# A change to a kernel

A Trainium2 kernel in raw Bass. Each change is traced through the code before it is run; then its result is given, and at the end why.

## The inputs

From the reference program:

~~~python
D_MODEL = 1024
BATCH = 1
SEQ = 256
DEPTH = 2
CHUNK = 64
N_A_LAYERS = DEPTH // 2
N_B_LAYERS = DEPTH - N_A_LAYERS
HEAD_DIM = 64
N_HEADS_A = D_MODEL // HEAD_DIM
N_HEADS_B = D_MODEL // HEAD_DIM
N_KV_HEADS_B = 4
GROUP_B = N_HEADS_B // N_KV_HEADS_B
WINDOW = 128
WINDOW_CHUNKS = WINDOW // CHUNK
Q_BLOCK = 128
D_FF = 2816
RMS_EPS = 1e-6
MACARON_WEIGHT = 0.5
N_NORMS = 6
kernel_name = "yoco_fox_swa_sink_macaron"
_drawn_inputs = setup_inputs
def setup_inputs(seed: int = 0) -> dict:
    key = jax.random.key(seed)
    ks = jax.random.split(key, 16)
    D, F = D_MODEL, D_FF
    hd_a = N_HEADS_A * HEAD_DIM
    hd_b = N_HEADS_B * HEAD_DIM
    kv_b = N_KV_HEADS_B * HEAD_DIM
    nrm = lambda k, shape, fan_in: jax.random.normal(k, shape, jnp.float32) * fan_in ** -0.5
    return {
        "x": jax.random.normal(ks[0], (BATCH, SEQ, D), jnp.float32),
        "ffn_w_gate": nrm(ks[1], (DEPTH, 2, D, F), D),
        "ffn_w_up": nrm(ks[2], (DEPTH, 2, D, F), D),
        "ffn_w_down": nrm(ks[3], (DEPTH, 2, F, D), F),
        "norm_g": 1.0 + 0.05 * jax.random.normal(ks[4], (DEPTH, N_NORMS, D), jnp.float32),
        "a_w_in": nrm(ks[5], (N_A_LAYERS, D, 3 * hd_a + N_HEADS_A), D),
        "a_b_f": jax.random.uniform(ks[6], (N_A_LAYERS, N_HEADS_A), jnp.float32, 1.0, 6.0),
        "a_w_o": nrm(ks[7], (N_A_LAYERS, hd_a, D), hd_a),
        "kv_norm_g": 1.0 + 0.05 * jax.random.normal(ks[8], (D,), jnp.float32),
        "b_w_kv": nrm(ks[9], (D, 2 * kv_b), D),
        "b_w_q": nrm(ks[10], (N_B_LAYERS, D, hd_b), D),
        "b_sinks": 0.5 * jax.random.normal(ks[11], (N_B_LAYERS, N_HEADS_B), jnp.float32),
        "b_w_o": nrm(ks[12], (N_B_LAYERS, hd_b, D), hd_b),
    }
def setup_inputs(seed=0):
    import zlib
    import numpy as np
    out = dict(_drawn_inputs(seed))
    spreads = {}
    factors = {}
    for name, (base, spread) in spreads.items():
        noise = np.random.default_rng([zlib.crc32(name.encode()), seed]).standard_normal(out[name].shape)
        drawn = base * np.exp(spread * noise) if base else spread * noise
        out[name] = __import__('jax').numpy.asarray(drawn.astype(out[name].dtype))
    for name, factor in factors.items():
        out[name] = (out[name] * factor).astype(out[name].dtype)
    return out
~~~

## The kernel

This version passes the check below. Parts that the changes do not touch are left out, as marked.

~~~python
from contextlib import ExitStack
import numpy as np
import concourse.bass as bass
from concourse import mybir
F32 = mybir.dt.float32
F32R = mybir.dt.float32r
ALU = mybir.AluOpType
ACT = mybir.ActivationFunctionType
AX = mybir.AxisListType
P = 128
NB = 2
D = 1024
# ... lines 13 to 16 left out
DH = 64
H = D // DH
PAIRS = H // 2
KVH = 4
COLS = 512
RING = 3
# ... lines 23 to 27 left out
GAINS = 3
GU = (0, 1)
HT = 2
Y = 4
SC = (0, 1)
PTB = (2, 3)
OT = 4
CB = 6
V0_BANKS = (2, 3)
Q1_BANKS = (6, 7)
ROWS = (5, 7)
def constants():
    k, s = np.arange(P)[:, None], np.arange(P)[None, :]
    ident = np.eye(P)
    tri = k <= s
    diag = np.where(s <= k, 0.0, MASKED)
    causal = np.concatenate([diag, np.zeros((P, P)), diag], 1)
    q0, q1, keys = k, k + P, np.arange(2 * P)[None, :]
    def band(q, key):
        near = (key // 64 <= q // 64) & (key // 64 >= q // 64 - 1)
        return np.where(near, np.abs(q - key), FAR)
    dist = np.concatenate([band(q0, keys[:, :P]), band(q1, keys)], 1)
    return np.concatenate([ident, tri, np.ones((P, P)), causal, dist], 1).astype(np.float32)
def trunk(nc, x_in, w_gate, w_up, w_down, norm_g, a_w_in, a_b_f, a_w_o, kv_norm_g, b_w_kv, b_w_q,
          b_sinks, b_w_o, tables, out):
    ctx = ExitStack()
    with ctx:
# ... lines 55 to 58 left out
        w_raw = sb("w_raw", [P, RING, 4, COLS])
        w_hi = sb("w_hi", [P, RING, 4, COLS], F32R)
        w_lo = sb("w_lo", [P, RING, 4, COLS], F32R)
# ... lines 62 to 71 left out
        zeros = sb("zeros", [P, COLS], F32R)
        rows = sb("rows", [P, NB, COLS])
        silu = rows[:, 0, :].rearrange("p (t f) -> p t f", t=NB)
        hid = rows[:, 1, :].rearrange("p (t f) -> p t f", t=NB)
        v_rows = sb("v_rows", [P, NB, D])
# ... lines 77 to 100 left out
        r_x = sb("r_x", [P, NB])
# ... lines 102 to 108 left out
        ps = ctx.enter_context(nc.psum_tensor("ps", [P, 8, 512], F32))
        raw_landed = [sem(f"raw_landed{i}") for i in range(RING)]
        hi_ready, lo_ready, unit_used = sem("hi_ready"), sem("lo_ready"), sem("unit_used")
        hi_half_ready, lo_half_ready = sem("hi_half_ready"), sem("lo_half_ready")
# ... lines 113 to 117 left out
        pool_step, dve_step, act_step = sem("pool_step"), sem("dve_step"), sem("act_step")
# ... lines 119 to 121 left out
        xt_hi_ready, xt_ready = sem("xt_hi_ready"), sem("xt_ready")
# ... lines 123 to 135 left out
        N_FFN, N_FOX, N_KV, N_SWA = 3 * STEPS, 16, 2, 8
        U_FFN0 = 0
        U_FOX = U_FFN0 + N_FFN
        U_FFN1 = U_FOX + N_FOX
        U_KV = U_FFN1 + N_FFN
        U_FFN2 = U_KV + N_KV
# ... lines 142 to 144 left out
        QK = [0, 4, 6, 10]
        V = [2, 8]
        F_OUT, S_OUT = 12, 4
        ROW_ORDER = ["qk0", "v0", "qk1", "qk2", "v1", "qk3", "kv", "q0", "q1"]
        TURN_ORDER = ["qk0", "qk1", "qk2", "qk3", "kv", "q0", "q1"]
        FFN_PREP = [0, 2, 4, 6]
        P_FOX, P_KV, P_SWA = 1, 3, 5
# ... lines 152 to 156 left out
        BOUNDARY = {1: 0, 2: 1, 3: 2, 5: 3, 6: 4}
        SUBLAYERS = len(POST)
        WEIGHT = [4.0, 1.0, 4.0, 4.0, 1.0, 4.0]
        QS = 2 * NB
        def made(order, name):
            return order.index(name) + 1
        def ot_bank(pair):
            last = pair % PAIRS - (PAIRS - 2)
            return OT if last < 0 else SC[last]
        def looped(i):
            return not isinstance(i, int)
        block = ctx.enter_context(nc.Block())
        @block.sync
        def _(sp):
            def load_gain(m):
                before = m - GAINS
                if before >= 0 and before in PRE:
                    sp.wait_ge(xg_ready, QS * (PRE.index(before) + 1))
                elif before >= 0:
                    sp.wait_ge(x_ready, QS * (POST.index(before) + 1))
# ... lines 177 to 179 left out
            def load(u, pieces, i=0):
                if u >= RING or looped(i):
                    sp.wait_ge(lo_ready, u - RING + 1 + 3 * i)
                for dst, src in pieces:
                    sp.dma_start(dst, src).then_inc(raw_landed[u % RING], 16)
            def columns(u, w, cols, half):
                width = COLS // len(cols)
                load(u, [(w_raw[:, u % RING, :, n * width:(n + 1) * width],
                          w[half * 4 * P:(half + 1) * 4 * P, col:col + width].rearrange("(k p) n -> p k n", p=P))
                         for n, col in enumerate(cols)])
            def gate_up(u, l, j, half, step, i=0):
                rws = slice(half * 4 * P, (half + 1) * 4 * P)
                cols = bass.ds(step * FC, FC)
                load(u, [(w_raw[:, u % RING, :, n * FC:(n + 1) * FC],
                          w[l, j, rws, cols].rearrange("(k p) f -> p k f", p=P))
                         for n, w in enumerate((w_gate, w_up))], i)
            def down(u, l, j, step, i=0):
                load(u, [(w_raw[:, u % RING, 2 * n:2 * n + 2, :].rearrange("p a b -> p (a b)"),
# ... lines 198 to 216 left out
            def output_projection(u, w):
                for n in range(4):
                    col = COLS * (1 - n % 2)
                    columns(u + n, w, [col, col + COLS // 2], n // 2)
# ... lines 221 to 223 left out
            fox_units = sorted([(QK[g], [g * 2 * P, D + g * 2 * P]) for g in range(4)]
                               + [(V[g], [2 * D + g * COLS, 2 * D + g * COLS + COLS // 2]) for g in range(2)])
            for u, cols in fox_units:
                for half in range(2):
                    columns(U_FOX + u + half, a_w_in[0], cols, half)
# ... lines 229 to 231 left out
            output_projection(U_FOX + F_OUT, a_w_o[0])
            ffn(1, [5, 6, 7])
            for half in range(2):
                columns(U_KV + half, b_w_kv, [0, COLS // 2], half)
            ffn(2, [8, 9])
            for n in range(4):
                columns(U_SWA + n, b_w_q[0], [(n // 2) * COLS, (n // 2) * COLS + COLS // 2], n % 2)
# ... lines 239 to 242 left out
            for t in range(NB):
                for half in range(2):
                    cols = slice(half * COLS, (half + 1) * COLS)
                    sp.wait_ge(x_ready, QS * (SUBLAYERS - 1) + 2 * t + half + 1)
                    sp.dma_start(out[0, t * P:(t + 1) * P, cols], x[:, t, cols]).then_inc(out_done, 16)
            sp.wait_ge(out_done, 16 * QS)
        @block.gpsimd
        def _(pool):
# ... lines 251 to 255 left out
            def reciprocal_rms(sums_of, dst, ready, n):
                t = n % NB
                chained(sums_of(r_tmp[:, n % 2, t:t + 1]))
                nc.gpsimd.tensor_tensor(dst[:, t:t + 1], r_tmp[:, n % 2, t:t + 1], half_power[:, :],
                                        ALU.pow).then_inc(ready, 1)
            def rms_y(b, t):
                pool.wait_ge(sq_y_ready, QS * b + 2 * t + 2)
                reciprocal_rms(lambda dst: nc.gpsimd.tensor_scalar(dst, ss_y[:, t, 0:1], ss_y[:, t, 1:2],
                                                                   WEIGHT[b] * EPS, ALU.add, ALU.add),
                               r_y, r_y_ready, NB * b + t)
            def rms_x(version, t):
                pool.wait_ge(sq_x_ready, NB * version + t + 1)
                reciprocal_rms(lambda dst: nc.gpsimd.tensor_scalar(dst, ss_x[:, t:t + 1], 1.0 / D, EPS, ALU.mult,
                                                                   ALU.add),
                               r_x, r_x_ready, NB * version + t)
# ... lines 271 to 280 left out
        def _(act):
# ... lines 282 to 287 left out
            def split(u, i=0):
                act.wait_ge(raw_landed[u % RING], DMAS * 16 * (u // RING + 1) + DMAS * 16 * i)
                if u >= RING or looped(i):
                    act.wait_ge(unit_used, u - RING + 1 + 3 * i)
                nc.scalar.activation(w_hi[:, u % RING], w_raw[:, u % RING], ACT.Copy).then_inc(hi_ready, 1)
            def split_in_halves(u):
                act.wait_ge(raw_landed[u], DMAS * 16)
                nc.scalar.activation(w_hi[:, u, 0:2], w_raw[:, u, 0:2], ACT.Copy).then_inc(hi_half_ready, 1)
                nc.scalar.activation(w_hi[:, u, 2:4], w_raw[:, u, 2:4], ACT.Copy).then_inc(hi_ready, 1)
            squared = []
            def square(src, dst, ready, value, scale=1.0):
                if squared:
                    act.wait_ge(*squared[-1])
                squared.append((ready, value))
                nc.scalar.activation(squares[:, 0:src.shape[-1]], src, ACT.Square, scale=scale,
                                     accum_out=dst).then_inc(ready, 1)
            def square_y(b, t, half):
                square(ps[:, Y + 2 * t + half, :], ss_y[:, t, half:half + 1], sq_y_ready,
                       QS * b + 2 * t + half + 1, scale=float(np.sqrt(WEIGHT[b] / D)))
            def square_x(version):
                for t in range(NB):
                    if version == 0:
                        act.wait_ge(x_landed[t], 16)
                    else:
                        act.wait_ge(x_ready, QS * (version - 1) + 2 * t + 2)
                    square(x[:, t, :], ss_x[:, t:t + 1], sq_x_ready, NB * version + t + 1)
            def xt_part(k, t, half):
                n = 2 * t + half
                act.wait_ge(xt_raw, QS * k + n + 1)
                nc.scalar.activation(xt_hi[:, k % 2, 4 * half:4 * half + 4, t * P:(t + 1) * P],
                                     ps[:, n, :].rearrange("p (c t) -> p c t", t=P),
                                     ACT.Copy).then_inc(xt_hi_ready, 1)
            def boundary(b, last_unit, k):
# ... lines 321 to 323 left out
                if k is not None:
                    split(last_unit + 2)
                    xt_part(k, 0, 0)
                act.wait_ge(unit_used, last_unit + 1)
                square_y(b, 1, 0)
                if k is not None:
                    xt_part(k, 0, 1)
                square_y(b, 1, 1)
                if k is not None:
                    split(last_unit + 3)
                    xt_part(k, 1, 0)
                    xt_part(k, 1, 1)
                    square_x(VERSION[k])
            def silu_step(f, u, n, i=0, first=False):
                for t in range(NB):
                    if t == 0:
                        act.wait_ge(gu0_ready, n + 1 + i)
                    else:
                        act.wait_ge(unit_used, u + 1 + 3 * i)
# ... lines 343 to 346 left out
                    nc.scalar.activation(silu[:, t, :], ps[:, GU[t], 0:FC], ACT.Silu,
                                         scale=r_x[:, t:t + 1]).then_inc(silu_ready, 1)
            def ht_part(n, i=0, dst=ht_hi):
                act.wait_ge(ht_raw, n + 1 + i)
                nc.scalar.activation(dst[:, :, :], ps[:, HT, :].rearrange("p (c t) -> p c t", c=2),
                                     ACT.Copy).then_inc(ht_hi_ready, 1)
            def ffn(f):
# ... lines 354 to 366 left out
                if f < 3:
                    split(u + 33)
                ht_part(n + STEPS - 1, dst=ht_last_hi)
            def rows_out(last_unit, dst, bank=ROWS[0]):
                act.wait_ge(unit_used, last_unit + 1)
                act.wait_ge(r_x_ready, NB * VERSION[P_FOX if last_unit < U_FFN1 else P_SWA] + NB)
                nc.scalar.activation(dst, ps[:, bank, :], ACT.Copy, scale=r_x[:, 0:1]).then_inc(rows_act, 1)
            def heads_out(name, dst, scale):
                act.wait_ge(rows_t, made(TURN_ORDER, name))
                nc.scalar.activation(dst, ps[:, ROWS[0], :].rearrange("p (c t) -> p c t", c=2), ACT.Copy,
                                     scale=scale).then_inc(heads_act, 1)
            def exps(pair):
                b, s, windowed = pair % 2, pair % 3, pair >= PAIRS
                act.wait_ge(neg_mx_ready, pair + 1)
                for j in range(2):
                    for t, cols in enumerate((slice(0, P), slice(P, SEG))):
                        last = nc.scalar.activation(probs[:, s, j, cols], probs[:, s, j, cols], ACT.Exp,
                                                    bias=neg_mx[:, b, j, t:t + 1], accum_out=sums[:, b, j, t:t + 1])
                if windowed:
                    last = nc.scalar.activation(sink_e[:, b], sink_d[:, b], ACT.Exp)
                last.then_inc(exp_ready, 1)
            def probs_t_out(pair):
                act.wait_ge(pt_raw, pair + 1)
                if pair >= 2:
                    act.wait_ge(ot_raw, pair - 1)
                for j in range(2):
                    last = nc.scalar.activation(probs_t[:, pair % 2, j, :], ps[:, PTB[j], 0:SEG], ACT.Copy)
                last.then_inc(pt_ready, 1)
            def ot_part(pair):
                act.wait_ge(ot_raw, pair + 1)
                nc.scalar.activation(xt_hi[:, 0, pair % PAIRS, :], ps[:, ot_bank(pair), 0:NB * P], ACT.Copy)\
                  .then_inc(ot_hi_ready, 1)
            def qk_rows_out(g):
                rows_out(U_FOX + QK[g] + 1, rows[:, 0, :])
            def q_out(g):
                heads_out(f"qk{g}", q_t[:, 2 * g:2 * g + 2, :], DH ** -0.5)
            act.wait_ge(pool_step, 1)
            load_table(ACT.Silu)
            xt_part(0, 0, 0)
            xt_part(0, 0, 1)
            split_in_halves(0)
            xt_part(0, 1, 0)
            xt_part(0, 1, 1)
            split_in_halves(1)
# ... lines 411 to 418 left out
            U = U_FOX
            act.wait_ge(small_landed, 48)
            act.wait_ge(zeros_ready, 3)
            nc.scalar.activation(wf_hi[:, :, 0:H], wf_raw[:, :, :], ACT.Copy).then_inc(wf_hi_ready, 1)
            boundary(0, U - 1, P_FOX)
# ... lines 424 to 426 left out
            nc.scalar.activation(f_rows[:, :], ps[0:H, 0, 0:NB * P], ACT.Copy).then_inc(f_rows_ready, 1)
# ... lines 428 to 435 left out
            nc.scalar.activation(c_t[:, :], ps[0:H, 1, 0:NB * P], ACT.Copy)
            nc.scalar.activation(c_tok[:, :, :], ps[:, 1, NB * P:NB * P + NB * H].rearrange("p (t h) -> p t h", h=H),
                                 ACT.Copy).then_inc(c_ready, 1)
            load_table(ACT.Exp)
            rows_out(U + V[0] + 1, v_rows[:, 0, 0:COLS], bank=V0_BANKS[0])
# ... lines 441 to 464 left out
            rows_out(U + V[1] + 1, v_rows[:, 0, COLS:D])
# ... lines 466 to 485 left out
            boundary(2, U_KV - 1, P_KV)
            xt_part(4, 0, 0)
            xt_part(4, 0, 1)
            split(U_FFN2 + 1)
            act.wait_ge(unit_used, U_KV + 2)
            act.wait_ge(r_x_ready, NB * VERSION[P_KV] + NB)
            for twin in range(2):
                nc.scalar.activation(rows[:, 0, :].rearrange("p (h s d) -> p h s d", s=2, d=DH)[:, :, twin, :],
                                     ps[:, ROWS[0], 0:KVH * DH].rearrange("p (h d) -> p h d", d=DH), ACT.Copy,
                                     scale=r_x[:, 0:1])
            nc.scalar.activation(v_rows[:, 0, 0:KVH * DH], ps[:, ROWS[0], KVH * DH:COLS], ACT.Copy,
                                 scale=r_x[:, 0:1]).then_inc(rows_act, 1)
            xt_part(4, 1, 0)
            xt_part(4, 1, 1)
            split(U_FFN2 + 2)
            heads_out("kv", k_t[:, 0:2, :], 1.0)
            ffn(2)
            U = U_SWA
            boundary(3, U - 1, P_SWA)
            load_table(ACT.Exp)
            rows_out(U + 1, rows[:, 0, :])
            split(U + 3)
            heads_out("q0", q_t[:, 0:2, :], DH ** -0.5)
            split(U + 4)
            exps(PAIRS)
            split(U + 5)
            exps(PAIRS + 1)
            for pair in range(PAIRS, 2 * PAIRS):
                probs_t_out(pair)
                if pair == PAIRS + 1:
                    heads_out("q1", q_t[:, 4:6, :], DH ** -0.5)
# ... lines 517 to 520 left out
                if pair == PAIRS:
                    rows_out(U + 3, rows[:, 0, :], bank=Q1_BANKS[0])
# ... lines 523 to 533 left out
        def _(dve):
            steps = [0]
            def chained(ins):
                steps[0] += 1
                ins.then_inc(dve_step, 1)
                dve.wait_ge(dve_step, steps[0])
            def split(u, i=0):
# ... lines 541 to 552 stand in the diff
            def pregain(k, t, half):
                cols = slice(half * COLS, (half + 1) * COLS)
                nc.vector.tensor_tensor(xg[:, t, cols], x[:, t, cols], gain(PRE[k], half), ALU.mult)\
                  .then_inc(xg_ready, 1)
            def output_times_gain(b, t, half):
                dve.wait_ge(sq_y_ready, QS * b + 2 * t + half + 1)
                steps[0] += 1
                nc.vector.tensor_tensor(xg[:, t, half * COLS:(half + 1) * COLS], ps[:, Y + 2 * t + half, :],
                                        gain(POST[b], half), ALU.mult).then_inc(dve_step, 1)
                return steps[0]
            def residual(b, t, half, step):
                cols = slice(half * COLS, (half + 1) * COLS)
# ... lines 565 to 568 left out
            def next_gain(b, k, t, half):
                dve.wait_ge(x_ready, QS * b + 2 * t + half + 1)
                pregain(k, t, half)
            def xt_part(k, t, half):
                n = 2 * t + half
                dve.wait_ge(xt_hi_ready, QS * k + n + 1)
                cols = (slice(None), k % 2, slice(4 * half, 4 * half + 4), slice(t * P, (t + 1) * P))
                nc.vector.tensor_tensor(xt_lo[cols], ps[:, n, :].rearrange("p (c t) -> p c t", t=P),
                                        xt_hi[cols].bitcast(F32), ALU.subtract).then_inc(xt_ready, 1)
            def boundary(b, last_unit, k):
                scaled = [output_times_gain(b, 0, half) for half in range(2)]
                for half in range(2):
                    residual(b, 0, half, scaled[half])
                    next_gain(b, k, 0, half)
# ... lines 583 to 594 stand in the diff
                for t in range(NB):
                    dve.wait_ge(silu_ready, NB * n + t + 1 + NB * i)
                    if n > 0 or looped(i):
                        dve.wait_ge(ht_raw, n + i)
                    nc.vector.scalar_tensor_tensor(out=hid[:, t, :], in0=ps[:, GU[t], FC:2 * FC],
                                                   scalar=r_x[:, t:t + 1], in1=silu[:, t, :], op0=ALU.mult,
                                                   op1=ALU.mult).then_inc(hid_ready, 1)
            def ht_part(n, i=0, hi=ht_hi, lo=ht_lo):
                dve.wait_ge(ht_hi_ready, n + 1 + i)
                nc.vector.tensor_tensor(lo[:, :, :], ps[:, HT, :].rearrange("p (c t) -> p c t", c=2),
                                        hi[:, :, :].bitcast(F32), ALU.subtract).then_inc(ht_ready, 1)
# ... lines 606 to 619 left out
                ht_part(n + STEPS - 1, hi=ht_last_hi, lo=ht_last_lo)
                if f < 3:
                    split(u + 33)
            def rows_out(last_unit, dst, bank=ROWS[1]):
                dve.wait_ge(unit_used, last_unit + 1)
                dve.wait_ge(r_x_ready, NB * VERSION[P_FOX if last_unit < U_FFN1 else P_SWA] + NB)
                nc.vector.tensor_scalar(dst, ps[:, bank, :], r_x[:, 1:2], None, ALU.mult).then_inc(rows_dve, 1)
            def heads_out(name, dst, scale):
                dve.wait_ge(rows_t, made(TURN_ORDER, name))
                nc.vector.tensor_scalar(dst, ps[:, ROWS[1], :].rearrange("p (c t) -> p c t", c=2), scale, None,
                                        ALU.mult).then_inc(heads_dve, 1)
            def logits(pair):
                p, b, s, windowed = pair % PAIRS, pair % 2, pair % 3, pair >= PAIRS
                if not windowed:
                    dve.wait_ge(cb_raw, p + 1)
                    spread = ps[:, CB, :].rearrange("p (h s) -> p h s", h=2)
                    for cols, src in ((slice(0, P), slice(0, P)), (slice(P, SEG), slice(0, 2 * P))):
                        width = cols.stop - cols.start
                        last = nc.vector.scalar_tensor_tensor(
# ... lines 639 to 645 left out
                for j in range(2):
# ... lines 647 to 651 left out
                    else:
                        for t, cols in enumerate((slice(0, P), slice(P, SEG))):
# ... lines 654 to 660 left out
                if windowed:
                    sink = sinks[:, 2 * p:2 * p + 2].unsqueeze(2).to_broadcast([P, 2, NB])
                    chained(nc.vector.tensor_tensor(mx[:, b], mx[:, b], sink, ALU.max))
                    nc.vector.tensor_tensor(sink_d[:, b], sink, mx[:, b], ALU.subtract)
                nc.vector.tensor_scalar(neg_mx[:, b], mx[:, b], -1.0, None, ALU.mult).then_inc(neg_mx_ready, 1)
            def normalise(pair):
# ... lines 667 to 671 left out
                for j in range(2):
                    for t, cols in enumerate((slice(0, P), slice(P, SEG))):
                        last = nc.vector.tensor_scalar(probs[:, s, j, cols], probs[:, s, j, cols],
                                                       recip[:, b, j, t:t + 1], None, ALU.mult)
                last.then_inc(probs_ready, 1)
            def ot_part(pair):
                dve.wait_ge(ot_hi_ready, pair + 1)
                nc.vector.tensor_tensor(xt_lo[:, 0, pair % PAIRS, :], ps[:, ot_bank(pair), 0:NB * P],
                                        xt_hi[:, 0, pair % PAIRS, :].bitcast(F32), ALU.subtract).then_inc(ot_ready, 1)
            def qk_rows_out(g):
                rows_out(U_FOX + QK[g] + 1, rows[:, 1, :])
            def k_out(g):
                heads_out(f"qk{g}", k_t[:, 2 * g:2 * g + 2, :], 1.0)
            for t in range(NB):
                dve.wait_ge(x_landed[t], 16)
                for half in range(2):
                    pregain(0, t, half)
# ... lines 689 to 698 stand in the diff
            dve.wait_ge(wf_hi_ready, 1)
            dve.wait_ge(table_landed, 16)
            nc.vector.tensor_tensor(wf_lo[:, :, 0:H], wf_raw[:, :, :], wf_hi[:, :, 0:H].bitcast(F32),
                                    ALU.subtract).then_inc(wf_ready, 1)
            boundary(0, U - 1, P_FOX)
            split(U + 2)
# ... lines 705 to 709 left out
            for t in range(NB):
                last = nc.vector.scalar_tensor_tensor(out=fz[:, 0, t, :], in0=f_tok[:, t, :], scalar=r_x[:, t:t + 1],
# ... lines 712 to 718 left out
            nc.vector.tensor_tensor(logf[:, :, :], fz[:, 0], fz[:, 3], ALU.subtract).then_inc(logf_ready, 1)
            split(U + 5)
            rows_out(U + V[0] + 1, v_rows[:, 1, 0:COLS], bank=V0_BANKS[1])
# ... lines 722 to 745 left out
            rows_out(U + V[1] + 1, v_rows[:, 1, COLS:D])
# ... lines 747 to 766 left out
            boundary(2, U_KV - 1, P_KV)
            for half in range(2):
                dve.wait_ge(xt_raw, QS * P_KV + 2)
                pregain(4, 0, half)
            split(U_FFN2)
            xt_part(4, 0, 0)
            xt_part(4, 0, 1)
            for half in range(2):
                dve.wait_ge(xt_raw, QS * P_KV + 4)
                pregain(4, 1, half)
            split(U_FFN2 + 1)
            dve.wait_ge(unit_used, U_KV + 2)
            dve.wait_ge(r_x_ready, NB * VERSION[P_KV] + NB)
            for twin in range(2):
                nc.vector.tensor_scalar(rows[:, 1, :].rearrange("p (h s d) -> p h s d", s=2, d=DH)[:, :, twin, :],
                                        ps[:, ROWS[1], 0:KVH * DH].rearrange("p (h d) -> p h d", d=DH), r_x[:, 1:2],
                                        None, ALU.mult)
            nc.vector.tensor_scalar(v_rows[:, 1, 0:KVH * DH], ps[:, ROWS[1], KVH * DH:COLS], r_x[:, 1:2], None,
                                    ALU.mult).then_inc(rows_dve, 1)
            xt_part(4, 1, 0)
            xt_part(4, 1, 1)
            split(U_FFN2 + 2)
            heads_out("kv", k_t[:, 2:4, :], 1.0)
            ffn(2)
            U = U_SWA
            boundary(3, U - 1, P_SWA)
            split(U + 2)
            rows_out(U + 1, rows[:, 1, :])
            heads_out("q0", q_t[:, 2:4, :], DH ** -0.5)
            logits(PAIRS)
            split(U + 3)
            normalise(PAIRS)
            logits(PAIRS + 1)
            logits(PAIRS + 2)
            for pair in range(PAIRS, 2 * PAIRS):
                if pair == PAIRS + 1:
                    rows_out(U + 3, rows[:, 1, :], bank=Q1_BANKS[1])
# ... lines 804 to 811 left out
                if pair == PAIRS + 1:
                    heads_out("q1", q_t[:, 6:8, :], DH ** -0.5)
# ... lines 814 to 824 left out
            for t in range(NB):
                scaled = [output_times_gain(5, t, half) for half in range(2)]
                for half in range(2):
                    residual(5, t, half, scaled[half])
        @block.tensor
        def _(pe):
            def transpose_x(k, t, half):
                pe.wait_ge(xg_ready, QS * k + 2 * t + half + 1)
                for c in range(4):
                    last = nc.tensor.transpose(ps[:, 2 * t + half, c * P:(c + 1) * P],
                                               xg[:, t, (4 * half + c) * P:(4 * half + c + 1) * P], ident)
                last.then_inc(xt_raw, 1)
            def half_unit(u, t, parity, half, bank, chunks=range(4)):
                slot = u % RING
                for k in chunks:
                    left = (slice(None), parity, 4 * half + k, slice(t * P, (t + 1) * P))
                    start, stop = half == 0 and k == 0, half == 1 and k == 3
                    nc.tensor.matmul(ps[:, bank, :], xt_hi[left], w_hi[:, slot, k, :], start=start, stop=False)
                    nc.tensor.matmul(ps[:, bank, :], xt_hi[left], w_lo[:, slot, k, :], start=False, stop=False)
                    last = nc.tensor.matmul(ps[:, bank, :], xt_lo[left], w_hi[:, slot, k, :], start=False, stop=stop)
                return last
            def unit(u, parity, half, banks, block0_done=None, i=0):
                pe.wait_ge(lo_ready, u + 1 + 3 * i)
                last = half_unit(u, 0, parity, half, banks[0])
                if block0_done is not None:
                    last.then_inc(block0_done, 1)
                half_unit(u, 1, parity, half, banks[1]).then_inc(unit_used, 1)
            def block0_of_first_units(k, u, parity, bank):
                for half in range(2):
                    transpose_x(k, 0, half)
                pe.wait_ge(xt_ready, QS * k + 1)
                pe.wait_ge(lo_ready, u + 1)
                half_unit(u, 0, parity, 0, bank)
# ... lines 858 to 894 stand in the diff
                half_unit(U_KV + 1, 1, 1, 1, ROWS[1]).then_inc(unit_used, 1)
                pe.wait_ge(xt_ready, QS * (k + 1) + 1)
                pe.wait_ge(lo_ready, u + 1)
                half_unit(u, 0, 0, 0, GU[0])
                pe.wait_ge(xt_ready, QS * (k + 1) + 2)
                pe.wait_ge(lo_ready, u + 2)
                half_unit(u + 1, 0, 0, 1, GU[0], range(2))
                transpose_x(k + 1, 1, 0)
                transpose_x(k + 1, 1, 1)
                half_unit(u + 1, 0, 0, 1, GU[0], range(2, 4)).then_inc(gu0_ready, 1)
                for half in range(2):
                    pe.wait_ge(xt_ready, QS * (k + 1) + half + 3)
                    half_unit(u + half, 1, 0, half, GU[1]).then_inc(unit_used, 1)
                turn("kv")
                heads_done("kv")
            def clear_y():
                for bank in range(Y, Y + 4):
                    nc.tensor.matmul(ps[:, bank, :], zeros[:, 0:P], zeros[:, :], start=True, stop=False,
# ... lines 913 to 920 left out
            def down_part(u, t, c, hi=ht_hi, lo=ht_lo, stop=False):
                slot, tokens = u % RING, slice(t * P, (t + 1) * P)
                for left, w in ((hi, w_hi), (hi, w_lo), (lo, w_hi)):
# ... lines 924 to 928 left out
            def down(u, n, i=0):
                pe.wait_ge(ht_ready, n + 1 + i)
                pe.wait_ge(lo_ready, u + 1 + 3 * i)
# ... lines 932 to 934 left out
                last.then_inc(unit_used, 1)
            def ffn(f):
# ... lines 937 to 939 left out
                else:
                    first_units(k, u, 0, GU, block0_done=gu0_ready)
# ... lines 942 to 952 left out
                pe.wait_ge(lo_ready, u + 32)
# ... lines 954 to 958 left out
                pe.wait_ge(lo_ready, u + 33)
                down_part(u + 32, 0, 0, ht_last_hi, ht_last_lo)
                down_part(u + 32, 0, 1, ht_last_hi, ht_last_lo, stop=True).then_inc(y0_ready, 1)
                down_part(u + 31, 1, 1).then_inc(unit_used, 1)
                down_part(u + 32, 1, 0, ht_last_hi, ht_last_lo)
                down_part(u + 32, 1, 1, ht_last_hi, ht_last_lo, stop=True).then_inc(unit_used, 1)
            def rows_done(name):
                pe.wait_ge(rows_act, made(ROW_ORDER, name))
                pe.wait_ge(rows_dve, made(ROW_ORDER, name))
            def heads_done(name):
                pe.wait_ge(heads_act, made(TURN_ORDER, name))
                pe.wait_ge(heads_dve, made(TURN_ORDER, name))
            def turn(name):
                rows_done(name)
                for c in range(4):
                    for t in range(NB):
                        at = ((c % 2) * 2 + t) * P
                        last = nc.tensor.transpose(ps[:, ROWS[c // 2], at:at + P], rows[:, t, c * P:(c + 1) * P],
                                                   ident)
                last.then_inc(rows_t, 1)
            def forget_gates():
                pe.wait_ge(wf_ready, 1)
                for c in range(DC):
                    for left, right in ((wf_hi, xt_hi), (wf_hi, xt_lo), (wf_lo, xt_hi)):
                        last = nc.tensor.matmul(ps[:, 0, 0:NB * P], left[:, c, :], right[:, P_FOX % 2, c, :],
                                                start=c == 0 and left is wf_hi and right is xt_hi,
# ... lines 985 to 1000 left out
            def scores(pair):
# ... lines 1002 to 1015 left out
                for j in range(2):
                    heads = slice(j * DH, (j + 1) * DH)
# ... lines 1018 to 1021 left out
            def transpose_probs(pair):
# ... lines 1023 to 1025 left out
                for j in range(2):
                    for n in range(3):
                        last = nc.tensor.transpose(ps[:, PTB[j], n * P:(n + 1) * P],
                                                   probs[:, pair % 3, j, n * P:(n + 1) * P], ident)
                last.then_inc(pt_raw, 1)
            def values(pair):
# ... lines 1032 to 1037 left out
                for j in range(2):
                    h = (2 * p + j) // 4 if pair >= PAIRS else 2 * p + j
                    v = v_rows[:, :, h * DH:(h + 1) * DH]
                    o = ps[j * DH:(j + 1) * DH, ot_bank(pair), 0:NB * P]
# ... lines 1042 to 1045 left out
            def out_part(u, n, t, pairs_done, chunks=range(4)):
                pe.wait_ge(lo_ready, u + n + 1)
                last = PAIRS - 2 if n == 1 and t == 0 else 4 * (n // 2) + chunks[-1] + 1
                pe.wait_ge(ot_ready, pairs_done + last)
                return half_unit(u + n, t, 0, n // 2, Y + 2 * t + 1 - n % 2, chunks)
            def output_rest(u, pairs_done, done=0):
# ... lines 1052 to 1054 left out
                out_part(u, 2, 0, pairs_done, range(3, 4))
                out_part(u, 3, 0, pairs_done, range(3, 4)).then_inc(y0_ready, 1)
                out_part(u, 2, 1, pairs_done, range(done, 4)).then_inc(unit_used, 1)
                out_part(u, 3, 1, pairs_done).then_inc(unit_used, 1)
            pe.wait_ge(ident_landed, 16)
            pe.wait_ge(zeros_ready, 3)
            ffn(0)
            pe.wait_ge(table_landed, 16)
            U = U_FOX
            first_units(P_FOX, U + QK[0], 1, ROWS)
            forget_gates()
            turn("qk0")
            forget_tokens()
            unit(U + V[0], 1, 0, V0_BANKS)
            forget_sums()
            unit(U + V[0] + 1, 1, 1, V0_BANKS)
            pe.wait_ge(c_ready, 1)
            heads_done("qk0")
            scores(0)
            unit(U + QK[1], 1, 0, ROWS)
# ... lines 1075 to 1077 left out
            unit(U + QK[1] + 1, 1, 1, ROWS)
# ... lines 1079 to 1083 left out
            unit(U + QK[2], 1, 0, ROWS)
# ... lines 1085 to 1087 left out
            unit(U + QK[2] + 1, 1, 1, ROWS)
# ... lines 1089 to 1093 left out
            unit(U + V[1], 1, 0, ROWS)
            values(3)
            transpose_probs(4)
            unit(U + V[1] + 1, 1, 1, ROWS)
            scores(5)
            rows_done("v1")
            unit(U + QK[3], 1, 0, ROWS)
            values(4)
            transpose_probs(5)
            unit(U + QK[3] + 1, 1, 1, ROWS)
# ... lines 1104 to 1110 left out
            out_part(U + F_OUT, 0, 1, 0).then_inc(unit_used, 1)
            transpose_probs(6)
            pe.wait_ge(decay_ready, PAIRS)
            out_part(U + F_OUT, 1, 1, 0).then_inc(unit_used, 1)
            values(6)
            transpose_probs(7)
            output_rest(U + F_OUT, 0)
            ffn(1)
            ffn(2)
            U = U_SWA
            first_units(P_SWA, U, 1, ROWS)
            pe.wait_ge(lo_ready, U + 3)
            half_unit(U + 2, 0, 1, 0, Q1_BANKS[0])
            turn("q0")
            heads_done("q0")
            scores(PAIRS)
            half_unit(U + 2, 1, 1, 0, Q1_BANKS[1]).then_inc(unit_used, 1)
            scores(PAIRS + 1)
            pe.wait_ge(lo_ready, U + 4)
            half_unit(U + 3, 0, 1, 1, Q1_BANKS[0])
            out = U + S_OUT
            for pair in range(PAIRS, 2 * PAIRS):
# ... lines 1133 to 1135 left out
                if pair == PAIRS:
                    half_unit(U + 3, 1, 1, 1, Q1_BANKS[1]).then_inc(unit_used, 1)
# ... lines 1138 to 1146 left out
                elif pair == PAIRS + 4:
                    out_part(out, 0, 0, PAIRS, range(3, 4))
                    out_part(out, 0, 1, PAIRS, range(3, 4)).then_inc(unit_used, 1)
# ... lines 1150 to 1153 left out
                elif pair == PAIRS + 6:
                    out_part(out, 1, 0, PAIRS).then_inc(unit_used, 1)
# ... lines 1156 to 1162 left out
def kernel(**inputs):
# ... lines 1164 to 1169 left out
    for name in [*_INS, "tables"]:
        a = _np.ascontiguousarray(constants() if name == "tables" else inputs[name])
        arrays[f"in_{name}_dram"] = a
        args.append(nc.dram_tensor(f"in_{name}_dram", a.shape, _mybir.dt.from_np(a.dtype), kind="ExternalInput").ap())
    for i, (shape, dtype) in enumerate(_OUTS):
        dt = _mybir.dt.from_np(_np.dtype(dtype))
        args.append(nc.dram_tensor(f"out_{i}_dram", shape, dt, kind="ExternalOutput").ap())
# ... lines 1177 to 1179 left out
~~~

## The check

Each version is built for the chip and then run in the instruction-level simulator with its race detector on. The run must end, and the outputs must be finite and agree with the reference within bounds. A version can fail by a data race, a semaphore race, a deadlock, NaN or inf, wrong values, a read of memory that it has not written, or a refusal by the build. The simulator fills memory that was never written with NaN and refuses most reads of bytes that still belong to an earlier tile.

## Change 1, to the kernel above

~~~diff
--- before.py
+++ after.py
@@ -541,12 +541,14 @@
                 dve.wait_ge(hi_ready, u + 1 + 3 * i)
                 nc.vector.tensor_tensor(w_lo[:, u % RING], w_raw[:, u % RING], w_hi[:, u % RING].bitcast(F32),
                                         ALU.subtract).then_inc(lo_ready, 1)
-            def split_in_halves(u, start=False):
-                for n, (needed, ready) in enumerate(((hi_half_ready, lo_half_ready), (hi_ready, lo_ready))):
-                    part = (slice(None), u % RING, slice(2 * n, 2 * n + 2))
-                    dve.wait_ge(*((needed, u + 1) if start else (hi_ready, u + 1)))
-                    nc.vector.tensor_tensor(w_lo[part], w_raw[part], w_hi[part].bitcast(F32),
-                                            ALU.subtract).then_inc(ready, 1)
+            def split_half(u, n):
+                part = (slice(None), u % RING, slice(2 * n, 2 * n + 2))
+                if n == 0 and u < 2:
+                    dve.wait_ge(hi_half_ready, u + 1)
+                else:
+                    dve.wait_ge(hi_ready, u + 1)
+                nc.vector.tensor_tensor(w_lo[part], w_raw[part], w_hi[part].bitcast(F32),
+                                        ALU.subtract).then_inc(lo_ready if n else lo_half_ready, 1)
             def gain(m, half):
                 dve.wait_ge(gain_landed[m % GAINS], 16 * (m // GAINS + 1))
                 return gains[:, m % GAINS, half * COLS:(half + 1) * COLS]
@@ -583,12 +585,13 @@
                 xt_part(k, 0, 0)
                 scaled = [output_times_gain(b, 1, 0)]
                 xt_part(k, 0, 1)
-                split_in_halves(last_unit + 2)
-                scaled.append(output_times_gain(b, 1, 1))
+                split_half(last_unit + 2, 0)
                 residual(b, 1, 0, scaled[0])
                 next_gain(b, k, 1, 0)
+                split_half(last_unit + 2, 1)
+                xt_part(k, 1, 0)
+                scaled.append(output_times_gain(b, 1, 1))
                 residual(b, 1, 1, scaled[1])
-                xt_part(k, 1, 0)
                 next_gain(b, k, 1, 1)
                 xt_part(k, 1, 1)
             def hid_step(n, i=0):
@@ -689,10 +692,12 @@
                 if t == 0:
                     for half in range(2):
                         xt_part(0, 0, half)
-            split_in_halves(0, start=True)
+            split_half(0, 0)
+            split_half(0, 1)
             for half in range(2):
                 xt_part(0, 1, half)
-            split_in_halves(1, start=True)
+            split_half(1, 0)
+            split_half(1, 1)
             split(2)
             ffn(0)
             U = U_FOX
@@ -858,37 +863,37 @@
                 pe.wait_ge(xt_ready, QS * k + 2)
                 pe.wait_ge(lo_half_ready, 2 + BOUNDARY[k] + 1)
                 half_unit(u + 1, 0, parity, 1, bank, range(2))
+                transpose_x(k, 1, 0)
                 pe.wait_ge(lo_ready, u + 2)
-                half_unit(u + 1, 0, parity, 1, bank, range(2, 3))
-                transpose_x(k, 1, 0)
-                last = half_unit(u + 1, 0, parity, 1, bank, range(3, 4))
-                transpose_x(k, 1, 1)
-                return last
+                return half_unit(u + 1, 0, parity, 1, bank, range(2, 4))
+            def block1_of_first_unit(k, u, parity, bank):
+                pe.wait_ge(xt_ready, QS * k + 3)
+                half_unit(u, 1, parity, 0, bank, range(2))
+                if k > 0:
+                    transpose_x(k, 1, 1)
+                half_unit(u, 1, parity, 0, bank, range(2, 4)).then_inc(unit_used, 1)
             def first_units(k, u, parity, banks, block0_done=None):
                 if k > 0:
                     last = block0_of_first_units(k, u, parity, banks[0])
                 else:
-                    for half in range(2):
-                        transpose_x(k, 0, half)
+                    for t in range(NB):
+                        for half in range(2):
+                            transpose_x(k, t, half)
                     pe.wait_ge(xt_ready, 2)
                     for half in range(2):
                         pe.wait_ge(lo_half_ready, half + 1)
                         half_unit(u + half, 0, parity, half, banks[0], range(2))
                         pe.wait_ge(lo_ready, u + half + 1)
                         last = half_unit(u + half, 0, parity, half, banks[0], range(2, 4))
-                        if half == 0:
-                            transpose_x(k, 1, 0)
-                            transpose_x(k, 1, 1)
                 if block0_done is not None:
                     last.then_inc(block0_done, 1)
-                for half in range(2):
-                    pe.wait_ge(xt_ready, QS * k + half + 3)
-                    half_unit(u + half, 1, parity, half, banks[1]).then_inc(unit_used, 1)
+                block1_of_first_unit(k, u, parity, banks[1])
+                pe.wait_ge(xt_ready, QS * k + 4)
+                half_unit(u + 1, 1, parity, 1, banks[1]).then_inc(unit_used, 1)
             def keys_values_and_first_units(u):
                 k = P_KV
                 block0_of_first_units(k, U_KV, 1, ROWS[0])
-                pe.wait_ge(xt_ready, QS * k + 3)
-                half_unit(U_KV, 1, 1, 0, ROWS[1]).then_inc(unit_used, 1)
+                block1_of_first_unit(k, U_KV, 1, ROWS[1])
                 transpose_x(k + 1, 0, 0)
                 transpose_x(k + 1, 0, 1)
                 pe.wait_ge(xt_ready, QS * k + 4)
~~~

### Trace

1. Hunks in order.
- Hunk 1 replaces the VectorE `split_in_halves` with `split_half(u, n)`. It touches `w_lo`, `w_raw`, `w_hi`, `hi_half_ready`, `hi_ready`, `lo_half_ready` and `lo_ready`.
- Hunk 2 reorders VectorE `boundary`. The second half split moves after `next_gain(b, k, 1, 0)`. `xt_part(k, 1, 0)`, which raises `xt_ready`, moves ahead of `output_times_gain(b, 1, 1)`, which touches bank Y+3, `xg` and `dve_step`.
- Hunk 3 changes the start-up calls to `split_half` for units 0 and 1.
- Hunk 4 changes TensorE. `transpose_x(k, 1, 0)` moves before the `lo_ready` wait. `transpose_x(k, 1, 1)` moves into the new `block1_of_first_unit`, halfway through block 1 of unit u. For k = 0 all four transposes go first. `first_units` and `keys_values_and_first_units` both call the new function.

2. Half split: does each half wait for its own bytes? For u = 0, n = 0 the wait is `hi_half_ready` 1, and n = 1 waits for `hi_ready` 1. ScalarE's `split_in_halves(0)` increments them after chunks 0:2 and 2:4. For u = 1 both values are 2. For u >= 2 both halves wait for `hi_ready` u+1, which the full ScalarE `split` gives. Each call pair adds one to `lo_half_ready` and one to `lo_ready`, as before. At boundary b = 0 the count goes from 2 to 3, and TensorE waits for `2 + BOUNDARY[1] + 1` = 3. At k = 5 it waits for 6, the fourth boundary split. The counts agree.

3. Start-up, k = 0. TensorE now issues transposes into banks 0, 1, 2, 3, waiting for `xg_ready` 1 to 4. Could VectorE be stuck before pregain 3? It runs pregain(0,0,0) and (0,0,1), then `xt_part(0, 0, half)`, which needs `xt_hi_ready` 1 and 2. ScalarE gives those from `xt_raw` 1 and 2, whose transposes need from VectorE only `xg_ready` 1 and 2. Pregains 3 and 4 follow. No cycle forms. TensorE writes bank 0 after `xt_ready` 2, when both engines have read banks 0 and 1. Block 1 waits for `xt_ready` 3 and then 4, and writes GU[1] = bank 1. Unit 0 of block 1 reads `xt_hi`/`xt_lo` chunks 0 to 3 for t = 1, exactly the half covered by value 3. `if k > 0` skips the repeated transpose, so `xt_raw` counts 4 in all.

4. Deadlock at a boundary, taking b = 0, last_unit = U-1, u = U, k = 1. TensorE waits in order for `xg_ready` 5 and 6, `xt_ready` 5, `lo_ready` u+1, `xt_ready` 6, `lo_half_ready` 3, `xg_ready` 7, `lo_ready` u+2 and `xt_ready` 7. It runs two chunks, then waits for `xg_ready` 8 and finally `xt_ready` 8. VectorE gives `xt_ready` 5 and 6, `lo_half_ready` 3, `x_ready`, `xg_ready` 7, `lo_ready` u+2, `xt_ready` 7, then the scaling, the residual, `xg_ready` 8, and `xt_ready` 8. VectorE's `xt_part(1, 1, 0)` needs `xt_hi_ready` 7. ScalarE reaches that after `square_y(b, 1, 1)` and `split(last_unit + 3)`. The latter needs `unit_used` last_unit+1, already true. Its raw load waits in `sp` for `lo_ready` u, also true. The printed waits make progress.

5. `xg` and `dve_step`. `output_times_gain(0, 1, 1)` writes `xg[:, 1, 512:1024]`. Transpose (1,1,1) reads it only after `xg_ready` 8, produced later by `next_gain(b, k, 1, 1)`. Transpose (1,1,0) reads columns 0:512, which are disjoint. `scaled.append` still precedes `residual(b, 1, 1, scaled[1])`. The body of `residual` is partly left out, but its step argument exists at each call.

6. PSUM banks: who still reads bank 7 when block 1 begins? `Y = 4`, so `output_times_gain(0, 1, 1)` reads `ps[:, Y + 2 * t + half, :]` = bank 4+2+1 = 7. `ROWS = (5, 7)`, and `first_units(P_FOX, U + QK[0], 1, ROWS)` passes banks[1] = 7. The first block-1 write is `half_unit(u, 1, parity, 0, bank, range(2))`, with start=True at k = 0 of the chunk loop. Its guard is `pe.wait_ge(xt_ready, QS * k + 3)`, value 7.

7. Which instruction raises `xt_ready` to 7? It is VectorE's `xt_part(1, 1, 0)`. The old order ran `scaled.append(output_times_gain(b, 1, 1))` and `residual(b, 1, 1, ...)` before it, so value 7 implied that bank 7 had been read. The new order is `xt_part(k, 1, 0)` and then `scaled.append(output_times_gain(b, 1, 1))`. Value 7 now arrives before the read of bank 7 is issued.

8. Does another wait close it? TensorE's earlier `xg_ready` 7 comes from `next_gain(b, k, 1, 0)`, and `lo_ready` u+2 comes from `split_half(last_unit + 2, 1)`; both precede the bank 7 read. `xg_ready` 8, which would imply the read, is waited for only inside `transpose_x(k, 1, 1)`, after two chunks (six matmuls) have gone into bank 7. `sq_y_ready` orders ScalarE's square before VectorE's read, but not that read before TensorE. Nothing orders the two accesses. The Trainium skill's PSUM page says that a TensorE write with a VectorE access in one bank and quadrant at once is a collision with no hardware arbitration. Here the FFN output for tokens 128 to 255, columns 512 to 1023, can also be overwritten before it is read.

9. Bank 5, the other ROWS bank, is read by `output_times_gain(0, 0, 1)` before `xt_part(k, 0, 0)`, so `xt_ready` 5 covers it. Boundaries into an FFN use GU banks 0 and 1, so block 1 writes bank 1, whose readers finished at value +2. `block1_of_first_unit(k, U_KV, 1, ROWS[1])` and `first_units(P_SWA, U, 1, ROWS)` repeat the bank 7 fault.

10. Forecast: no build refusal and no cycle appears in the printed lines. The first fault met is at the first FFN-to-attention boundary, k = 1: TensorE's write of bank 7 is unordered with VectorE's read of it. It holds on every run, because the ordering edge is missing and both sides are released by the same VectorE instruction. Wrong values could follow, but the race detector should report the data race first.

Verdict before the run: it fails with a data race (chance of passing: 3 in 100).

### Result

The version failed with a data race.

~~~text
PsumBankConflict: PSUM bank conflict (core 0): PE WRITE(ps) and the earlier DVE READ(ps) both use PSUM bank 7, partitions 0-31, and nothing orders them: the earlier instruction is DVE instruction #93 and engine PE is only synchronized with DVE instructions through #92.
Prior Instruction I-1465 : DVE TensorTensor wait:S[gain_landed1]>=16 out=[dt.float32@xg_set+1536:[[2048, 128], [1, 512]]] in=[dt.float32@ps_set+3584:[[4096, 128], [1, 512]], dt.float32@gains_set+1536:[[3072, 128], [1, 512]]] op=AluOpType.mult  update:S[dve_step]++1
Current Instruction I-2724 :  PE Matmult wait:S[xt_ready]>=7 out=[dt.float32@ps_set+3584:[[4096, 128], [1, 512]]] in=[dt.float32r@w_hi_set:[[6144, 128], [1, 512]], dt.float32r@xt_hi_set+2176:[[4096, 128], [1, 128]]] start_tensor_calc=True stop_tensor_calc=False tile_size=(128, 128) tile_position=(0, 0) 
~~~

## Trying a fix

Steps 6 to 8 found this: I-1465, VectorE #93, is `output_times_gain(0, 1, 1)` reading bank 7; I-2724 writes it after `xt_ready` 7, which covers VectorE only through #92, `xt_part(1, 1, 0)`. Putting the read first in the shared `boundary` mends k = 3 and 5 too.

~~~diff
--- before.py
+++ after.py
@@ -590,6 +590,6 @@
                 next_gain(b, k, 1, 0)
                 split_half(last_unit + 2, 1)
+                scaled.append(output_times_gain(b, 1, 1))
                 xt_part(k, 1, 0)
-                scaled.append(output_times_gain(b, 1, 1))
                 residual(b, 1, 1, scaled[1])
                 next_gain(b, k, 1, 1)
~~~

With the read ahead of `xt_part(k, 1, 0)`, the wait for `xt_ready` QS * k + 3 covers it before block 1 writes bank 7. No count changes. The read needs `sq_y_ready` QS * b + 4, which ScalarE gives before its `split(last_unit + 3)` and `xt_part(k, 1, 0)`, so no cycle appears. `residual` still follows its scaling. The remaining risk is a fault hidden behind this first one, such as the moved transposes; the printed waits cover those. Chance of passing: 93 in 100.

The patched version passed the check.

The pass confirms that the check reports no conflict once the bank 7 read precedes `xt_part(k, 1, 0)`; the patched version was not run on a chip. The patch cures the fault at all three boundaries that use `ROWS[1]`. It gives up one swap: that `xt_part` waits behind the scaling again, also where block 1 writes `GU[1]`, bank 1, and needs no such order. The other moves stay, and no other printed place needs mending.

## Why change 1 failed

The deciding rule, from the Trainium skill's PSUM page, is that two engines' accesses to one bank and quadrant must be ordered. A semaphore value vouches only for what is ordered before its increment. Before the change, VectorE queued the bank 7 read ahead of `xt_part(k, 1, 0)`, so TensorE's wait covered both.

A chip could give wrong results: the page reports wrong reads, and the matmul can overwrite output not yet read (not run).

The trace in hindsight. The forecast of a data race was right, and steps 6 to 8 decided it. One phrase in step 10 is false: "both sides are released by the same VectorE instruction". Only TensorE's write is released by that `xt_part`; the read follows it in the queue and has its own waits, `sq_y_ready` and `gain_landed`. The missing edge stands regardless. Step 9's repeats at k = 3 and k = 5 follow from the code, but no run shows them failing; the patched version orders all three in the shared `boundary`. Step 4 rests partly on left-out lines, such as the start of ScalarE's `boundary`. The failing run does not settle its progress claim for that order beyond the conflict; the patched version ran to the end with the read placed earlier.

To carry over. When a producer's increment is moved ahead of another instruction on the same engine, list every bank or buffer that waiters on that value reuse, and check that each earlier access to it is still ordered before the increment or is covered by another wait.
